# A change to a kernel

A Trainium2 kernel in raw Bass. Each change is traced through the code before it is run; then its result is given, and at the end why.

## The inputs

From the reference program:

~~~python
D_MODEL = 1024
BATCH = 1
SEQ = 2048
DEPTH = 1
DEC_BATCH = 8
DEC_SEQ = 4
PAST_LEN = 4096
PAGE_SIZE = 128
HEAD_DIM = 64
D_ATT = D_MODEL // 2
N_HEADS = D_ATT // HEAD_DIM
N_KV_HEADS = 2
IDX_HEADS = 4
IDX_DIM = 64
TOPK_MAX = 256
Q_BLOCK = 128
N_BUCKETS = 32
MAX_DISTANCE = 128
D_SSD = D_MODEL - D_ATT
SSD_HEAD_DIM = 64
SSD_HEADS = D_SSD // SSD_HEAD_DIM
SSD_GROUPS = 2
D_STATE = 64
CONV_W = 4
CONV_DIM = D_SSD + 2 * SSD_GROUPS * D_STATE
SSD_CHUNK = 128
N_EXPERT_GROUPS = 4
EXPERTS_PER_GROUP = 8
N_EXPERTS = N_EXPERT_GROUPS * EXPERTS_PER_GROUP
TOP_K_INNER = 2
D_EXPERT = D_MODEL // 2
ROW_BLOCK = 128
EPS = 1e-6
SPLIT_SIZES = (D_ATT, N_KV_HEADS * HEAD_DIM, N_KV_HEADS * HEAD_DIM, IDX_HEADS * IDX_DIM, IDX_DIM, IDX_HEADS, D_SSD, CONV_DIM, SSD_HEADS)
IN_DIM = D_ATT + 4 * N_KV_HEADS * HEAD_DIM // 2 + IDX_HEADS * IDX_DIM + IDX_DIM + IDX_HEADS + D_SSD + CONV_DIM + SSD_HEADS
kernel_name = 'hymba_dsa_ssd_hier_moe_step'
~~~

The reference program's inputs, by name, type and shape:

~~~text
x_prompt: float32 [1, 2048, 1024]
x_sample: float32 [8, 4, 1024]
cache_k: float32 [1, 320, 128, 2, 64]
cache_v: float32 [1, 320, 128, 2, 64]
cache_kidx: float32 [1, 320, 128, 64]
state_conv: float32 [1, 8, 3, 768]
state_ssm: float32 [1, 8, 8, 64, 64]
page_table: int32 [8, 32]
rel_bias: float32 [32, 8]
norm1_w: float32 [1, 1024]
w_in: float32 [1, 1024, 2380]
conv_w: float32 [1, 4, 768]
conv_b: float32 [1, 768]
dt_bias: float32 [1, 8]
a_log: float32 [1, 8]
d_skip: float32 [1, 8]
ssd_norm_w: float32 [1, 512]
w_out: float32 [1, 1024, 1024]
norm2_w: float32 [1, 1024]
w_router_group: float32 [1, 1024, 4]
b_router_group: float32 [1, 4]
w_router_expert: float32 [1, 1024, 32]
b_router_expert: float32 [1, 32]
w_gate: float32 [1, 32, 1024, 512]
w_up: float32 [1, 32, 1024, 512]
w_down: float32 [1, 32, 512, 1024]
norm_f_w: float32 [1024]
~~~

## The kernel

This version passes the check below. Parts that the changes do not touch are left out, as marked.

~~~python
from contextlib import ExitStack
import numpy as np
import concourse.bass as bass
from concourse import mybir
F32 = mybir.dt.float32
I32 = mybir.dt.int32
U32 = mybir.dt.uint32
BF16 = mybir.dt.bfloat16
ALU = mybir.AluOpType
ACT = mybir.ActivationFunctionType
AX = mybir.AxisListType
ds = bass.ds
P = 128
D = 1024
KD = D // P
SEQ = 2048
DEC_B, DEC_T = 8, 4
DEC = DEC_B * DEC_T
TOK = SEQ + DEC
# ... lines 20 to 24 left out
HD = 64
HEADS, KVH, IDXH = 8, 2, 4
TOPK = 256
SSD_H, SSD_G, STATE = 8, 2, 64
CONV_DIM = 768
CT = CONV_DIM // P
XBC0, Z0, DT0 = 1604, 1092, 2372
IN_DIM = 2380
NEXP = 32
# ... lines 34 to 38 left out
BR = 64
MAXBLK = 98
GROUP = 4
GW = GROUP * P
NG = TILES // GROUP
BUCKETS = 32
BITS = 31
FREE = 2
# ... lines 47 to 55 left out
def constants():
# ... lines 57 to 63 left out
    same = d[:, None] // DEC_T == d[None, :] // DEC_T
# ... lines 65 to 95 left out
    cols, at = {}, 0
# ... lines 97 to 104 left out
ROWK = 8
PER = P * ROWK // PAGE
MG = NPAGE // PER
PSEG = PAST // MG
SEG = PSEG + DEC_T
def picks():
# ... lines 111 to 123 left out
    cols, at = {}, 0
# ... lines 125 to 128 left out
PICK, PK = picks()
SHIFTS = np.arange(BITS - 1, -1, -1)
BITROW = np.ascontiguousarray(np.broadcast_to(np.concatenate([1 << SHIFTS, [0], SHIFTS, [0]]).astype(np.int32), (P, 2 * (BITS + 1))))
class Alloc:
    def __init__(self, nc, stage):
        self.nc, self.stage, self.ctx, self.sems = nc, stage, ExitStack(), []
# ... lines 135 to 145 left out
    def sem(self, name):
        sem = self.nc.alloc_semaphore(name=f"{self.stage}_{name}")
        self.sems.append(sem)
        return sem
    def block(self):
        return self.ctx.enter_context(self.nc.Block())
def bc(ap, shape):
    return ap.to_broadcast(list(shape))
# ... lines 154 to 156 left out
def load_down(sp, io, buf, e, sem):
    sp.dma_start(buf[:], io["w_down"][0, e].rearrange("(k p) f -> p k f", p=P)).then_inc(sem, 16)
def project(nc, io, keep):
    with Alloc(nc, "pj") as a:
        w = a.sb("w", [P, KD, IN_DIM])
        x = a.sb("x", [P, GROUP, D])
        junk = keep["xs"][:, 0:D]
        xT = a.sb("xT", [P, KD, GW])
        stage = a.sb("stage", [P, 2, GW])
        qis = a.sb("qis", [P, 2, GW])
        xst = a.sb("xst", [P, 2, 3 + GW])
        halo = a.sb("halo", [P, CT, 3])
        act = a.sb("act", [P, 2, GW])
        rows = a.sb("rows", [P, GROUP, P])
        zst = a.sb("zst", [P, 2, 512])
        n1 = a.sb("n1", [P, KD])
        cw = a.sb("cw", [P, CT, 5])
        ssq = a.sb("ssq", [P, GROUP])
        ms = a.sb("ms", [P, GROUP])
        rstd = a.sb("rstd", [P, GROUP])
# ... lines 177 to 184 stand in the diff
        ub, xb, cand, took = (a.sb(n, [P, GROUP], I32) for n in ("ub", "xb", "cand", "took"))
        lo16, hi16 = a.sb("lo16", [P, SHARE], I32), a.sb("hi16", [P, SHARE], I32)
        cnt, lim, need, low = (a.sb(n, [P, GROUP]) for n in ("cnt", "lim", "need", "low"))
        zero = a.sb("zero", [P, 1])
        rb, rb31 = a.sb("rb", [BUCKETS, HEADS]), a.sb("rb31", [BUCKETS, HEADS])
        rl = U[:, 0:IDXH * 512].rearrange("p (h n) -> p h n", h=IDXH)
        hits = [U[:, n * (MASKN // 2):(n + 1) * (MASKN // 2)].bitcast(BF16) for n in range(GROUP)]
        eq, cum = U[:, 0:MASKN], U[:, MASKN:2 * MASKN]
        vec = U[:, 0:HEADS * 384].rearrange("p (h c) -> p h c", c=384)
        rbb = sc[0:BUCKETS, 0:HEADS * P].rearrange("p (h c) -> p h c", c=P)
        tp = [a.ps(f"tp{n}") for n in range(2)]
# ... lines 196 to 217 stand in the diff
            return at, at + BESIDE[g][m]
        def steps_rows(g, s):
            at = sum(BESIDE[g]) + sum(ROWS[g][0:s])
# ... lines 221 to 226 stand in the diff
        def row_of(h, s):
            at = sum(keys(h, j) for j in range(s))
            return sc[:, at:at + keys(h, s)]
        def blocks_before(h, s, kc):
            return GROUP * sum(range(1, h + 1)) + s * (h + 1) + kc
        def width(h, s, kc):
            return GW if kc < h else P * (s + 1)
# ... lines 234 to 238 left out
        def _(sp):
            for s in range(GROUP):
                sp.dma_start(x[:, s, :], xp[0, s * P:(s + 1) * P, :]).then_inc(x_in[s], 16)
            sp.dma_start(rb[:], io["rel_bias"]).then_inc(par_in, 16)
# ... lines 243 to 249 stand in the diff
            sp.dma_start(bits_i[:], io["bitrow"]).then_inc(bits_in, 16)
            for k in range(KD):
                sp.dma_start(w[:, k, Z0:IN_DIM], io["w_in"][0, k * P:(k + 1) * P, Z0:IN_DIM]).then_inc(w_b, 16)
# ... lines 253 to 255 left out
            def store_masks(h):
                for s in range(GROUP):
                    sp.wait_ge(mask_ok, GROUP * h + s + 1)
                    sp.dma_start(io["mask"][GROUP * h + s][:, 0:keys(h, s)], row_of(h, s)).then_inc(mask_st, 16)
            for g in range(NG):
# ... lines 261 to 271 left out
                t0 = g * GW
                for m in range(4):
                    sp.wait_ge(cm_free, FREE + use_chunk(g, m) + 1)
                    sp.dma_start(io["qT"][m][:, t0:t0 + GW], stage[:, m % 2, :]).then_inc(st_out[m % 2], 16)
                if g + 1 == NG:
                    sp.wait_ge(cm_free, FREE + use_chunk(g, 6) + 1)
                    for m in range(2):
                        sp.dma_start(io["qiT"][m][:, t0:t0 + GW], qis[:, m, :]).then_inc(qi_st, 16)
                for m in range(CT):
                    sp.wait_ge(silud, CT * g + m + 1)
                    sp.dma_start(io["xactT"][m, :, t0:t0 + GW], act[:, m % 2, :]).then_inc(act_out[m % 2], 16)
                for s in range(GROUP):
                    n = g * GROUP + s
                    r0 = n * P
                    sp.wait_ge(rw_free, FREE + n + 1)
                    sp.dma_start(io["k_prompt"].rearrange("l b t g d -> (l b t) (g d)")[r0:r0 + P, :], rows[:, s, :]).then_inc(row_out_st[s], 16)
                    sp.dma_start(io["v_prompt"].rearrange("l b t g d -> (l b t) (g d)")[r0:r0 + P, :], keep["V"][:, n, :]).then_inc(row_out_st[s], 16)
                    sp.dma_start(io["kidx_prompt"].rearrange("l b t d -> (l b t) d")[r0:r0 + P, :], kid[:, s, :]).then_inc(row_out_st[s], 16)
                    sp.wait_ge(z_free, FREE + n + 1)
                    sp.dma_start(io["z"][r0:r0 + P, :], zst[:, s % 2, :]).then_inc(z_out[s % 2], 16)
# ... lines 292 to 306 stand in the diff
                sp.wait_ge(act_out[i], 16 * CT // 2 * NG)
                sp.wait_ge(z_out[i], 16 * 2 * NG)
            for s in range(GROUP):
                sp.wait_ge(row_out_st[s], 48 * NG)
            sp.wait_ge(qi_st, 32)
# ... lines 312 to 314 left out
        def _(pool):
            pool.memset(half[:], -0.5)
            pool.memset(halo[:], 0.0).then_inc(powd, 1)
# ... lines 318 to 324 left out
            def conv(g, m):
                n = CT // 2 * g + m // 2
                here, dst = xst[:, m % 2, :], act[:, m % 2, :]
# ... lines 328 to 336 left out
                for j in range(1, 4):
                    pool.tensor_scalar(tap[:], here[:, j:j + GW], cw[:, m, j:j + 1], None, ALU.mult)
                    pool.drain()
                    ins = pool.tensor_tensor(dst, dst, tap[:], ALU.add)
# ... lines 341 to 352 left out
        def _(v):
# ... lines 354 to 356 left out
            v.wait_ge(par_in, 16 * 3)
            v.tensor_tensor(rb[:], rb[:], rb31[:], ALU.subtract)
            v.drain()
            v.tensor_copy(rbb, bc(rb[:].unsqueeze(2), [BUCKETS, HEADS, P])).then_inc(rb_ok, 1)
            v.sem_inc(xt_ready, FREE)
            v.sem_inc(rw_free, FREE)
# ... lines 363 to 365 left out
            def turned_out(g, parts, subs):
                for s in range(subs):
                    for hf in range(2):
                        v.wait_ge(turned, 2 * (g * GROUP + s) + hf + 1)
# ... lines 370 to 381 stand in the diff
                v.tensor_copy(here[:, 0:3], halo[:, m, :])
                v.wait_ge(cm_free, FREE + use_chunk(g, 8 + m) + 1)
                v.drain()
# ... lines 385 to 391 stand in the diff
                    v.wait_ge(row_out_st[s], 48 * (n // GROUP))
                src = rw[s % 2]
                v.tensor_copy(rows[0:parts, s, :], src[0:parts, 0:128])
                v.tensor_copy(keep["V"][0:parts, n, :], src[0:parts, 128:256])
# ... lines 396 to 406 stand in the diff
                    wd = width(h, s, kc)
                    dst = row[:, GW * kc:GW * kc + wd]
                    v.drain()
                    if kc == h:
                        if s:
                            v.memset(dst[:, 0:P * s], 0.0)
                        v.tensor_scalar(dst[:, P * s:wd], keep["before"], LOW, None, ALU.mult)
                    for hd in range(IDXH):
                        weight = keep["widx"][:, GROUP * h + s, hd:hd + 1]
                        v.drain()
                        v.wait_ge(relu_ok, IDXH * blocks_before(h, s, kc) + hd + 1)
                        if kc < h and hd == 0:
# ... lines 419 to 439 left out
            def steps(h, k0, k1):
                for k in range(k0, k1):
                    v.scalar_tensor_tensor(cand[:], ub[:], bits_i[:, k:k + 1], xb[:], ALU.bitwise_or, ALU.bitwise_xor)
                    v.drain().then_inc(cand_ok, 1)
                    count(h, by_vector(h), ALU.is_lt)
                    v.drain()
                    v.wait_ge(acnt_ok, BITS * h + k + 1)
                    v.tensor_tensor(took[:], cnt[:], lim[:], ALU.is_le)
                    v.drain()
                    shift = bits_i[:, BITS + 1 + k:BITS + 2 + k]
                    v.scalar_tensor_tensor(ub[:], took[:], shift, ub[:], ALU.logical_shift_left, ALU.bitwise_or)
                    v.drain()
            def masks(h):
                mine = slice(by_scalar(h)[0], GROUP)
                part = slice(0, GROUP - mine.start)
                v.tensor_tensor(cand[:], ub[:], xb[:], ALU.bitwise_xor)
                v.drain()
                count(h, by_scalar(h), ALU.is_gt)
                v.drain()
                v.tensor_scalar(took[:, mine], cnt[:, mine], float(TOPK), None, ALU.is_ge)
                v.tensor_scalar(lo16[:, part], ub[:, mine], 0xFFFF, None, ALU.bitwise_and)
                v.tensor_scalar(hi16[:, part], ub[:, mine], 16, None, ALU.logical_shift_right)
                v.drain()
                v.tensor_tensor(lo16[:, part], lo16[:, part], took[:, mine], ALU.add)
                v.drain()
                v.tensor_scalar(took[:, mine], lo16[:, part], 16, None, ALU.logical_shift_right)
                v.tensor_scalar(lo16[:, part], lo16[:, part], 0xFFFF, None, ALU.bitwise_and)
                v.drain()
                v.tensor_tensor(hi16[:, part], hi16[:, part], took[:, mine], ALU.add)
                v.drain()
                v.tensor_scalar(hi16[:, part], hi16[:, part], 16, None, ALU.logical_shift_left)
                v.drain()
                v.tensor_tensor(ub[:, mine], hi16[:, part], lo16[:, part], ALU.bitwise_or)
                v.drain()
                v.tensor_tensor(cand[:, mine], ub[:, mine], xb[:, mine], ALU.bitwise_xor)
                if h == 0:
                    v.memset(cand[:, 0:TOPK // P].bitcast(F32), -3.0e38)
                v.drain()
                count(h, range(GROUP), ALU.is_gt)
                v.tensor_scalar(low[:], cand[:].bitcast(F32), 0.5 * LOW, None, ALU.max)
                v.drain()
                v.tensor_scalar(need[:], cnt[:], -1.0, float(TOPK), ALU.mult, ALU.add)
                v.drain()
                for s in range(GROUP):
                    n = keys(h, s)
                    drop_mask(v, row_of(h, s), cand[:, s:s + 1].bitcast(F32), need[:, s:s + 1], low[:, s:s + 1],
                              eq[:, 0:n], cum[:, 0:n], bc(zero[:], [P, n])).then_inc(mask_ok, 1)
            means(0, P, GROUP)
            turned_out(0, P, GROUP)
            for h in range(HEADS):
                v.wait_ge(vec_ok, h + 1)
                v.tensor_copy(vec[:, h, :], zp[h % 2][:, 0:384]).then_inc(vec_cp, 1)
            v.wait_ge(bits_in, 16 * 6)
            for g in range(NG):
# ... lines 494 to 499 stand in the diff
                        index_scores(h, s)
                    sign(h)
                for m in range(14):
                    if g:
# ... lines 504 to 537 stand in the diff
            act_e.wait_ge(normed, 1)
            act_e.sem_inc(cm_free, FREE)
            act_e.sem_inc(z_free, FREE)
            def squares(g, parts, subs):
                for s in range(subs):
                    act_e.drain()
                    act_e.wait_ge(x_in[s], 16 * g + 16)
# ... lines 545 to 570 stand in the diff
                        act_e.wait_ge(conved_p if m % 2 else conved_v, q // 2)
# ... lines 572 to 582 stand in the diff
                if n >= 2:
                    act_e.wait_ge(z_out[s % 2], 16 * (n // 2))
                act_e.activation(zst[:, s % 2, :], zp[s % 2][:], ACT.Copy).then_inc(z_free, 1)
            def positive(h, s, kc):
                b = blocks_before(h, s, kc)
                for hd in range(IDXH):
                    act_e.wait_ge(idx_ok, IDXH * b + hd + 1)
                    if b:
                        act_e.wait_ge(sc_ok, IDXH * (b - 1) + hd + 1)
                    bank = (rw if hd < 2 else zp)[hd % 2]
                    act_e.activation(rl[:, hd, 0:width(h, s, kc)], bank[:, 0:width(h, s, kc)], ACT.Relu).then_inc(relu_ok, 1)
            def steps(h, k0, k1):
                for k in range(k0, k1):
                    act_e.wait_ge(cand_ok, BITS * h + k + 1)
                    for s in by_scalar(h):
                        act_e.activation(hits[s][:, 0:keys(h, s)], row_of(h, s), ACT.Sign, bias=cand[:, s:s + 1].bitcast(F32),
                                         scale=-1.0, accum_out=cnt[:, s:s + 1])
                    act_e.drain().then_inc(acnt_ok, 1)
            squares(0, P, GROUP)
            for g in range(NG):
# ... lines 603 to 616 stand in the diff
                    if g:
                        steps(h, *steps_beside(g, m))
                silu(g, CT - 2)
                silu(g, CT - 1)
                if g + 1 < NG:
                    squares(g + 1, P, GROUP)
                for s in range(GROUP):
                    z_copy(g * GROUP + s, s)
                    if g:
                        steps(h, *steps_rows(g, s))
# ... lines 627 to 642 stand in the diff
            ident = keep["ident"]
            def turn(n, s, parts):
                pe.wait_ge(normed, n + 2)
                for hf in range(2):
                    pe.wait_ge(xt_ready, 2 * n + hf + 1)
                    for k in range(4):
                        mm = pe.transpose(tp[hf][:, k * P:k * P + parts], x[0:parts, s, (4 * hf + k) * P:(4 * hf + k + 1) * P],
                                          ident[0:parts, 0:parts])
                    mm.then_inc(turned, 1)
            def chan_cols(m):
# ... lines 653 to 656 left out
                return ({4: 512, 5: 768, 6: 768 + P}.get(m, XBC0 + (m - 8) * P),), P
            def chunk(g, m, width_, k0=0, k1=KD):
                u = use_chunk(g, m)
                starts, cols = chan_cols(m)
                if k0 == 0:
                    pe.wait_ge(cm_free, u + 1)
                for k in range(k0, k1):
                    for n, c0 in enumerate(starts):
                        mm = pe.matmul(cm[u % 2][cols * n:cols * n + cols, 0:width_], w[:, k, c0:c0 + cols], xT[:, k, 0:width_],
                                       start=(k == 0), stop=(k == KD - 1))
                if k1 == KD:
                    mm.then_inc(cm_done, 1)
            def index_products(h, s, kc):
                wd = width(h, s, kc)
                b = blocks_before(h, s, kc)
                for h0 in (0, 2):
                    if b:
                        pe.wait_ge(relu_ok, IDXH * (b - 1) + h0 + 2)
                    for hd in (h0, h0 + 1):
                        hs = slice(HD * (hd % 2), HD * (hd % 2) + HD)
                        bank = (rw if hd < 2 else zp)[hd % 2]
                        pe.matmul(bank[:, 0:wd], qis[hs, hd // 2, P * s:P * s + P], keep["kiT"][hs, GW * kc:GW * kc + wd],
                                  start=True, stop=True).then_inc(idx_ok, 1)
            def token_major(n, s, parts):
                pe.wait_ge(rw_free, n + 1)
                for c0, c1, o in ((512, 768, 0), (1024, Z0, 256), (DT0, IN_DIM, 324)):
                    for k in range(KD):
                        mm = pe.matmul(rw[s % 2][0:parts, o:o + c1 - c0], xT[:, k, s * P:s * P + parts], w[:, k, c0:c1],
                                       start=(k == 0), stop=(k == KD - 1))
                mm.then_inc(rw_done, 1)
                pe.wait_ge(z_free, n + 1)
# ... lines 688 to 698 stand in the diff
                    pe.wait_ge(vec_cp, h - 1)
                pe.matmul(zp[h % 2][:, 0:384], rbb[:, h, :], keep["bucket_prompt"][0:BUCKETS, :], start=True, stop=True).then_inc(vec_ok, 1)
                if h == 1:
                    for s in range(GROUP):
                        turn(s, s, P)
            for g in range(NG):
# ... lines 705 to 707 left out
                pe.wait_ge(xt_ready, (g + 1) * (2 * GROUP) + FREE)
                if g:
                    pe.wait_ge(rw_free, FREE + GROUP * g)
# ... lines 711 to 716 stand in the diff
                    blocks = blocks_beside(g, m)
                    chunk(g, CHUNKS[m], GW, 0, KD // 2)
# ... lines 719 to 725 stand in the diff
                    pe.wait_ge(relu_ok, IDXH * blocks_before(g, 0, 0))
# ... lines 727 to 748 stand in the diff
        H2 = SSD_H // SSD_G
        ones = a.sb("ones", [P, P])
        after = a.sb("after", [P, P])
# ... lines 752 to 771 left out
        xw = a.sb("xw", [P, SSD_H, HD])
        xD = a.sb("xD", [P, SSD_H, HD])
        brow = a.sb("brow", [P, P])
        dec = a.sb("dec", [P, SSD_H, P])
# ... lines 776 to 781 left out
        S = a.sb("S", [P, H2, HD])
# ... lines 783 to 785 left out
        par_in, xa_in, z_in = a.sem("par_in"), [a.sem(f"xa_in{n}") for n in range(2)], [a.sem(f"z_in{n}") for n in range(2)]
# ... lines 787 to 869 left out
        def _(v):
# ... lines 871 to 873 left out
            v.tensor_copy(ident_b[:], keep["ident"])
# ... lines 875 to 877 left out
            v.tensor_tensor(vv[:], keep["dtr"][:], bc(dtb[:].unsqueeze(1), full), ALU.add)
# ... lines 879 to 908 left out
            def scale(c):
# ... lines 910 to 916 left out
            def chunk(j, b, more):
                c = 2 * j + b
                per = lambda t: bc(t[:, ds(c, 1), :].squeeze(1).unsqueeze(2), hd)
                v.wait_ge(brow_ok, c + 1)
                for n in range(2):
                    v.wait_ge(dec_ok, 2 * c + n + 1)
                    g3 = bc(pb[:, P + n * P:2 * P + n * P].unsqueeze(1), [P, 4, P])
                    v.tensor_tensor(dec[:, 4 * n:4 * n + 4, :], dec[:, 4 * n:4 * n + 4, :], g3, ALU.mult).then_inc(w_ok, 1)
                v.wait_ge(yo_ok, c + 1)
                v.tensor_tensor(y[:], pyo[:].rearrange("p (h d) -> p h d", d=HD), per(eacs), ALU.mult)
                for g in range(2):
                    gs = slice(HD * g, HD * g + HD)
                    v.tensor_tensor(S[gs], S[gs], bc(cdec[gs, ds(c, 1), H2 * g:H2 * g + H2].squeeze(1).unsqueeze(2), [HD, H2, HD]), ALU.mult)
                v.drain()
                v.tensor_tensor(y[:], y[:], xD[:], ALU.add)
                v.wait_ge(st_ok, c + 2)
                v.tensor_tensor(S[:], S[:], pst[:, 0:256].rearrange("p (h d) -> p h d", d=HD), ALU.add).then_inc(s_new, 1)
                v.drain()
                v.wait_ge(yd_ok, c + 2)
                v.tensor_tensor(y[:], y[:], pyd[:].rearrange("p (h d) -> p h d", d=HD), ALU.add)
                v.drain()
                v.wait_ge(silu_ok, c + 1)
                v.tensor_tensor(y[:], y[:], zc[:, b, :].rearrange("p (h d) -> p h d", d=HD), ALU.mult).then_inc(y_raw, 1)
                if more:
                    scale(c + 1)
                v.wait_ge(sq_ok, 2 * c + 2)
                v.tensor_scalar(ms[:], ssq[:], 1.0 / 256, EPS, ALU.mult, ALU.add).then_inc(ms_ok, 1)
                v.wait_ge(pow_ok, c + 1)
                v.wait_ge(y_stored, c + 1)
                for g in range(2):
                    ins = v.scalar_tensor_tensor(yo_sb[:, b, 256 * g:256 * g + 256], y[:, 4 * g:4 * g + 4, :].rearrange("p h d -> p (h d)"),
                                                 rstd[:, g:g + 1], normw[:, 256 * g:256 * g + 256], ALU.mult, ALU.mult)
                ins.then_inc(y_ok, 1)
                v.drain()
# ... lines 951 to 957 left out
        def _(pe):
            ident = keep["ident"]
# ... lines 960 to 1013 left out
def ssd_sample(nc, io, keep):
    with Alloc(nc, "sd") as a:
# ... lines 1016 to 1021 left out
        S = a.sb("S", [P, B8, 256])
# ... lines 1023 to 1028 left out
        dec = a.sb("dec", [R, SSD_H, R])
        cdec = a.sb("cdec", [P, B8, SSD_H])
        acs, rest, wend, eacs = (a.sb(n, [R, SSD_H]) for n in ("acs", "rest", "wend", "eacs"))
        xdt, xw, xD, y = (a.sb(n, [R, SSD_H, HD]) for n in ("xdt", "xw", "xD", "y"))
# ... lines 1033 to 1035 left out
        par_in, raw_in, prep_v, smalls, sums, rows_ok, seg_ok, s_turned, s_copied, exps, segexp, scaled, w_ok, yo_ok, yd_ok, st_ok, s_new, y_raw, sq_ok, ms_ok, pow_ok, y_ok, o_turned, o_copied, stored = (
            a.sem(n) for n in ("par_in", "raw_in", "prep_v", "smalls", "sums", "rows_ok", "seg_ok", "s_turned", "s_copied", "exps", "segexp",
                               "scaled", "w_ok", "yo_ok", "yd_ok", "st_ok", "s_new", "y_raw", "sq_ok", "ms_ok", "pow_ok", "y_ok", "o_turned",
                               "o_copied", "stored"))
        block = a.block()
        cd = keep["dec"]
        upto, same, nafter, inb = cd[0:R, 0:R], cd[0:R, R:2 * R], cd[0:R, 2 * R:3 * R], cd[0:R, 3 * R:3 * R + B8]
        dt, dA = keep["dt"][0:R, TILES, :], keep["dA"][0:R, TILES, :]
        xd = keep["xactd"]
# ... lines 1045 to 1086 left out
        def _(v):
# ... lines 1088 to 1124 left out
            for n in range(4):
                ins = v.tensor_tensor(S[:, 2 * n:2 * n + 2, :], S[:, 2 * n:2 * n + 2, :], tb[n][:].rearrange("p (b q) -> p b q", q=256), ALU.add)
# ... lines 1127 to 1132 left out
            v.tensor_tensor(y[:], y[:], keep["zd"][:].rearrange("p (h d) -> p h d", d=HD), ALU.mult).then_inc(y_raw, 1)
# ... lines 1134 to 1136 left out
            for g in range(2):
                ins = v.scalar_tensor_tensor(yo[:, 256 * g:256 * g + 256], y[:, 4 * g:4 * g + 4, :].rearrange("p h d -> p (h d)"),
# ... lines 1139 to 1141 left out
        def _(pe):
            ident = keep["ident"]
# ... lines 1144 to 1189 left out
PSEG = PAST // 4
SEG = PSEG + DEC_T
def score_sample(nc, io, keep):
    with Alloc(nc, "ss") as a:
        B, T = DEC_B, DEC_T
# ... lines 1195 to 1198 left out
        kid = a.sb("kid", [P, B, MG, ROWK * HD])
# ... lines 1200 to 1246 left out
            v.tensor_scalar(idx[:].rearrange("p b m -> p (b m)"), pts[:], float(PAGE // ROWK), pick[:, PK["row"][0]:PK["row"][1]], ALU.mult, ALU.add).then_inc(sm["idx_ok"], 1)
# ... lines 1248 to 1254 left out
                    v.tensor_copy(qib[HD * half:HD * half + HD, :, T * h:T * h + T], keep["qiTd"][hs, h // 2, :].rearrange("p (b t) -> p b t", t=T))
# ... lines 1256 to 1274 left out
        def _(pe):
            ident = keep["ident"]
            def shift(b):
                at = PK["shift"][0] + T * (B - 1 - b)
# ... lines 1279 to 1352 left out
def attend_prompt(nc, io, keep):
    with Alloc(nc, "ap") as a:
# ... lines 1355 to 1363 left out
        L = a.sb("L", [P, 2, 2, SEQ])
        PT = a.sb("PT", [P, 2, SEQ])
        zero = a.sb("zero", [P, 1])
        last = a.sb("last", [P, 2, 2, 512])
# ... lines 1368 to 1372 left out
        R = a.sb("R", [P, 512])
# ... lines 1374 to 1384 left out
        par_in, bias_in, relu_ok, sc_ok, near_ok, masked = (a.sem(n) for n in ("par_in", "bias_in", "relu_ok", "sc_ok", "near_ok", "masked"))
# ... lines 1386 to 1396 left out
        def row_of(s):
            at = sum(keys(j) for j in range(s))
# ... lines 1399 to 1401 left out
        def pieces(i):
            n = P * (i + 1)
            first = n % 512 or 512
            return [(0, first)] + [(o, 512) for o in range(first, n, 512)]
        def blocks(i):
            n = P * (i + 1)
            return [(o, min(512, n - o)) for o in range(0, n, 512)]
        def index_block(n):
            s, kc = n // NG, n % NG
# ... lines 1411 to 1460 left out
        def _(pool):
# ... lines 1462 to 1488 left out
            def scale(i):
# ... lines 1490 to 1513 left out
        def _(s_):
# ... lines 1515 to 1522 left out
            def count(step):
                s_.wait_ge(cand_ok, step + 1)
                for i in range(MINE, GROUP):
                    s_.activation(hits[i][:, 0:keys(i)], row_of(i), ACT.Sign, bias=cand[:, i:i + 1].bitcast(F32),
                                  scale=-1.0, accum_out=cnt[:, i:i + 1])
# ... lines 1528 to 1573 left out
                    v.tensor_scalar(dst[:, P * s:w], keep["before"], LOW, None, ALU.mult)
# ... lines 1575 to 1790 left out
def attend_sample(nc, io, keep):
    with Alloc(nc, "as") as a:
        B, T = DEC_B, DEC_T
        R = HEADS * T
        K = a.sb("K", [P, 2, MG, ROWK * P])
        V = a.sb("V", [P, 2, MG, ROWK * P])
        KT = a.sb("KT", [P, PAST])
        L = a.sb("L", [P, SEG])
# ... lines 1799 to 1924 left out
                    v.tensor_copy(qbd[gs, :, g, c, :], keep["qTd"][gs, c, :].rearrange("p (b t) -> p b t", t=T))
# ... lines 1926 to 1979 left out
            def masks(b):
                if b:
                    pe.wait_ge(sm["exp_ok"], b)
                    pe.wait_ge(sm["o_ok"], b)
                for i in range(2):
                    pe.matmul(SB[:, i, :], msel[:, b, :], x[:, 512 * i:512 * i + 512], start=True, stop=False)
                pe.matmul(M[:, 0:T], msel[:, b, :], x[:, PSEG:SEG], start=True, stop=False)
# ... lines 1987 to 2078 left out
        tp = [a.ps(f"tp{n}") for n in range(2)]
# ... lines 2080 to 2281 left out
            v.tensor_copy(keep["blocks"][0:1, 1:NEXP + 1], incl[0:1, :])
# ... lines 2283 to 2345 left out
        rows = a.sb("rows", [P, MAXBLK + 1], I32)
        cur = a.sb("cur", [P, 1], I32)
        xg = a.sb("xg", [P, D // 2])
        xT = a.sb("xT", [P, 4, 2, BR])
# ... lines 2350 to 2354 left out
        tp, pgu, ph, py = a.ps("tp"), a.ps("pgu"), a.ps("ph"), a.ps("py")
# ... lines 2356 to 2518 left out
        par_in, mixed, sq_ok, ms_ok, pow_ok, o_ok = (a.sem(n) for n in ("par_in", "mixed", "sq_ok", "ms_ok", "pow_ok", "o_ok"))
# ... lines 2520 to 2602 left out
def trunk_step(nc, io, stages=99):
# ... lines 2604 to 2607 left out
    io["blocks"] = nc.dram_tensor("blocks", (1, NEXP + 1), I32).ap()
    with Alloc(nc, "keep") as a:
        keep = {
            "const": a.sb("const", [P, CONST.shape[1]]),
            "kT": a.sb("kT", [P, TOK]), "kiT": a.sb("kiT", [P, TOK]), "V": a.sb("V", [P, TILES + 1, P]),
            "widx": a.sb("widx", [P, TILES + 1, IDXH]), "dtr": a.sb("dtr", [P, TILES + 1, SSD_H]),
            "xactd": a.sb("xactd", [P, CT, DEC]), "qTd": a.sb("qTd", [P, 4, DEC]), "qiTd": a.sb("qiTd", [P, 2, DEC]),
            "zd": a.sb("zd", [DEC, 512]), "dt": a.sb("dt", [P, TILES + 1, SSD_H]), "dA": a.sb("dA", [P, TILES + 1, SSD_H]),
# ... lines 2616 to 2622 left out
        for k, (c0, c1) in CCOL.items():
# ... lines 2624 to 2657 left out
    io, arrays = {}, {}
# ... lines 2659 to 2661 left out
        io[name] = nc.dram_tensor(f"in_{name}", arr.shape, _mybir.dt.from_np(arr.dtype), kind="ExternalInput").ap()
    for name, arr in (("const", CONST), ("pick", PICK), ("bitrow", BITROW)):
        arrays[f"in_{name}"] = arr
        io[name] = nc.dram_tensor(f"in_{name}", arr.shape, _mybir.dt.from_np(arr.dtype), kind="ExternalInput").ap()
    for name, shape in OUTPUTS:
        io[name] = nc.dram_tensor(f"out_{name}", shape, _mybir.dt.float32, kind="ExternalOutput").ap()
# ... lines 2668 to 2670 left out
~~~

## The check

Each version is built for the chip and then run in the instruction-level simulator with its race detector on. The run must end, and the outputs must be finite and agree with the reference within bounds. A version can fail by a data race, a semaphore race, a deadlock, NaN or inf, wrong values, a read of memory that it has not written, or a refusal by the build. The simulator fills memory that was never written with NaN and refuses most reads of bytes that still belong to an earlier tile. The race detector takes semaphore waits and drains, with what follows from them, as order. Queue order serves between TensorE's matmuls and transposes, except in the row-tile case below; on another engine it does not order a compute instruction's write after an earlier compute instruction's read, whatever the distance. It also counts as data races, when nothing orders them, two engines on one PSUM bank and 32-partition quadrant, reads included; two matmuls from different row tiles of one tiling mode into one bank and quadrant; and two Pool instructions in which different Q7 cores both read or both write the same 16 partitions, the cores being counted from each operand's start partition. A wait on an engine's compute instruction covers its earlier compute instructions. Most reads of SBUF or PSUM bytes last written under another tensor's name are refused, padding included.

## Change 1, to the kernel above

~~~diff
--- before.py
+++ after.py
@@ -177,8 +177,9 @@
         half = a.sb("half", [P, GROUP])
         kid = a.sb("kid", [P, GROUP, HD])
         tap = a.sb("tap", [P, GW])
-        xdec = tap[:, 0:CT * 7 * DEC_B].rearrange("p (m n) -> p m n", m=CT)
-        xtail, ctail, scst = x[0:DEC, 2, 0:CONV_DIM], x[0:3, 1, 0:CONV_DIM], x[0:3 * DEC_B, 3, 0:CONV_DIM]
+        xdec = tap[:, 0:CT * 7 * DEC_B].rearrange("p (m b j) -> p m b j", m=CT, j=7)
+        dk, ctail, scst = x[:, 2, 0:CONV_DIM], x[0:3 * CT, 1, 0:P], x[0:3 * DEC_B, 3, 0:CONV_DIM]
+        dprod = x[:, 1, 2 * P:2 * P + CT * DEC].rearrange("p (m b t) -> p m b t", m=CT, t=DEC_T)
         sc = a.sb("sc", [P, MASKW])
         U = a.sb("U", [P, 2 * MASKN])
         bits_i = a.sb("bits_i", [P, 2 * (BITS + 1)], I32)
@@ -196,22 +197,22 @@
         cm = [a.ps(f"cm{n}") for n in range(2)]
         rw = [a.ps(f"rw{n}") for n in range(2)]
         zp = [a.ps(f"zp{n}") for n in range(2)]
-        w_a, w_b, par_in, sc_in, bits_in = (a.sem(n) for n in ("w_a", "w_b", "par_in", "sc_in", "bits_in"))
+        w_q, w_a, w_b, par_in, sc_in, bits_in = (a.sem(n) for n in ("w_q", "w_a", "w_b", "par_in", "sc_in", "bits_in"))
         x_in = [a.sem(f"x_in{s}") for s in range(GROUP)]
         names = ("sq", "mean", "powd", "normed", "turned", "xt_ready", "cm_done", "cm_free", "conved_v", "conved_p", "silud", "rw_done", "rw_free",
-                 "z_done", "z_free", "st_turned", "st_copied", "raw_done", "raw_free", "last_out", "qi_st")
+                 "z_done", "z_free", "st_turned", "st_copied", "d_done", "d_copied", "d_turned", "d_act", "d_conv", "tail_t", "tail_ok", "last_out", "qi_st")
         (sq, mean, powd, normed, turned, xt_ready, cm_done, cm_free, conved_v, conved_p, silud, rw_done, rw_free,
-         z_done, z_free, st_turned, st_copied, raw_done, raw_free, last_out, qi_st) = (a.sem(n) for n in names)
+         z_done, z_free, st_turned, st_copied, d_done, d_copied, d_turned, d_act, d_conv, tail_t, tail_ok, last_out, qi_st) = (a.sem(n) for n in names)
         st_out, act_out, z_out = ([a.sem(f"{n}{i}") for i in range(2)] for n in ("st_out", "act_out", "z_out"))
         row_out_st = [a.sem(f"row_st{s}") for s in range(GROUP)]
         rb_ok, vec_ok, vec_cp, skew_w, idx_ok, relu_ok = (a.sem(n) for n in ("rb_ok", "vec_ok", "vec_cp", "skew_w", "idx_ok", "relu_ok"))
         sc_ok, cand_ok, acnt_ok, mask_ok, mask_st = (a.sem(n) for n in ("sc_ok", "cand_ok", "acnt_ok", "mask_ok", "mask_st"))
         block = a.block()
         xp, xs = io["x_prompt"], io["x_sample"]
-        CHUNKS = (0, 1, 2, 3, 4, 7, 5, 6, 8, 9, 10, 11, 12, 13)
+        CHUNKS = (0, 1, 2, 3, 4, 7, 8, 5, 6, 9, 10, 11, 12, 13)
         def use_chunk(g, m):
             return 14 * g + CHUNKS.index(m)
-        BESIDE = {1: [0, 0] + [3] * 10 + [1, 0], 2: [0] * 4 + [2] * 10, 3: [0] * 6 + [2, 1] * 4}
+        BESIDE = {1: [0, 0] + [3] * 10 + [1, 0], 2: [0] * 4 + [2] * 10, 3: [0] * 7 + [2, 1, 2, 2, 1, 2, 2]}
         ROWS = {1: [0, 0, 0, 0], 2: [4, 4, 3, 0], 3: [3, 3, 3, 3]}
         def steps_beside(g, m):
             at = sum(BESIDE[g][0:m])
@@ -221,6 +222,8 @@
             return at, at + ROWS[g][s]
         def blocks_beside(g, m):
             every = [(s, kc) for s in range(GROUP) for kc in range(g)]
+            if g + 1 == NG:
+                return every[3 * (m - 3):3 * (m - 3) + 3] if m >= 3 else []
             return every[2 * m:2 * m + 2]
         def keys(h, s):
             return GW * h + P * (s + 1)
@@ -243,7 +246,9 @@
             sp.dma_start(rb31[:], io["rel_bias"][BUCKETS - 1:BUCKETS, :].to_broadcast([BUCKETS, HEADS])).then_inc(par_in, 16)
             sp.dma_start(n1[:], io["norm1_w"][0].rearrange("(k p) -> p k", p=P), allow_slow_non_contiguous=True).then_inc(par_in, 16)
             for k in range(KD):
-                sp.dma_start(w[:, k, 0:Z0], io["w_in"][0, k * P:(k + 1) * P, 0:Z0]).then_inc(w_a, 16)
+                sp.dma_start(w[:, k, 0:512], io["w_in"][0, k * P:(k + 1) * P, 0:512]).then_inc(w_q, 16)
+            for k in range(KD):
+                sp.dma_start(w[:, k, 512:Z0], io["w_in"][0, k * P:(k + 1) * P, 512:Z0]).then_inc(w_a, 16)
             for j in range(4):
                 sp.dma_start(cw[:, :, j], io["conv_w"][0, j].rearrange("(m p) -> p m", p=P), allow_slow_non_contiguous=True).then_inc(bits_in, 16)
             sp.dma_start(cw[:, :, 4], io["conv_b"][0].rearrange("(m p) -> p m", p=P), allow_slow_non_contiguous=True).then_inc(bits_in, 16)
@@ -292,15 +297,14 @@
                 if g == 1:
                     store_masks(0)
             n = NG * GROUP
-            sp.wait_ge(rw_free, FREE + n + 1)
-            sp.dma_start(io["k_sample"].rearrange("l b t g d -> (l b t) (g d)"), rows[0:DEC, 0, :]).then_inc(last_out, 16)
-            sp.dma_start(io["v_sample"].rearrange("l b t g d -> (l b t) (g d)"), keep["V"][0:DEC, n, :]).then_inc(last_out, 16)
-            sp.dma_start(io["kidx_sample"].rearrange("l b t d -> (l b t) d"), kid[0:DEC, 0, :]).then_inc(last_out, 16)
-            sp.wait_ge(raw_free, 2)
-            sp.dma_start(io["conv_prompt"][0, 0], ctail).then_inc(last_out, 16)
-            sp.wait_ge(raw_free, 4)
+            sp.wait_ge(tail_ok, 1)
+            sp.dma_start(io["conv_prompt"][0, 0].rearrange("j (m c) -> m j c", m=CT), ctail).then_inc(last_out, 16)
+            sp.wait_ge(d_copied, 5)
+            sp.dma_start(io["k_sample"].rearrange("l b t g d -> (l b t) (g d)"), dk[DEC:2 * DEC, 0:P]).then_inc(last_out, 16)
+            sp.dma_start(io["v_sample"].rearrange("l b t g d -> (l b t) (g d)"), dk[DEC:2 * DEC, P:2 * P]).then_inc(last_out, 16)
+            sp.dma_start(io["kidx_sample"].rearrange("l b t d -> (l b t) d"), dk[DEC:2 * DEC, 512:512 + HD]).then_inc(last_out, 16)
             for b in range(DEC_B):
-                sp.dma_start(io["conv_sample"][0, b], xtail[b * DEC_T + 1:(b + 1) * DEC_T, :]).then_inc(last_out, 16)
+                sp.dma_start(io["conv_sample"][0, b], dk[3 * DEC + b * DEC_T + 1:3 * DEC + (b + 1) * DEC_T, :]).then_inc(last_out, 16)
             sp.wait_ge(last_out, 16 * (4 + DEC_B))
             for i in range(2):
                 sp.wait_ge(st_out[i], 16 * 2 * NG)
@@ -370,12 +374,6 @@
                         v.tensor_tensor(xT[:, 4 * hf:4 * hf + 4, s * P:s * P + parts],
                                         tp[hf][:].rearrange("p (k t) -> p k t", t=P)[:, :, 0:parts],
                                         bc(n1[:, 4 * hf:4 * hf + 4].unsqueeze(2), [P, 4, parts]), ALU.mult).then_inc(xt_ready, 1)
-            def taps(m, src, dst):
-                v.tensor_scalar(dst, src(0), cw[:, m, 0:1], cw[:, m, 4:5], ALU.mult, ALU.add)
-                for j in range(1, 4):
-                    v.drain()
-                    ins = v.scalar_tensor_tensor(dst, src(j), cw[:, m, j:j + 1], dst, ALU.mult, ALU.add)
-                ins.then_inc(conved_v, 1)
             def conv(g, m):
                 n = CT // 2 * g + m // 2
                 here = xst[:, m % 2, :]
@@ -385,7 +383,12 @@
                 v.tensor_copy(halo[:, m, :], here[:, GW:GW + 3])
                 if n:
                     v.wait_ge(act_out[m % 2], 16 * n)
-                taps(m, lambda j: here[:, j:j + GW], act[:, m % 2, :])
+                dst = act[:, m % 2, :]
+                v.tensor_scalar(dst, here[:, 0:GW], cw[:, m, 0:1], cw[:, m, 4:5], ALU.mult, ALU.add)
+                for j in range(1, 4):
+                    v.drain()
+                    ins = v.scalar_tensor_tensor(dst, here[:, j:j + GW], cw[:, m, j:j + 1], dst, ALU.mult, ALU.add)
+                ins.then_inc(conved_v, 1)
             def row_out(n, s, parts):
                 v.wait_ge(rw_done, n + 1)
                 if n >= GROUP:
@@ -396,11 +399,6 @@
                 v.tensor_copy(kid[0:parts, s, :], src[0:parts, 256:320])
                 v.tensor_scalar(keep["widx"][0:parts, n, :], src[0:parts, 320:324], 0.0625, None, ALU.mult)
                 v.tensor_copy(keep["dtr"][0:parts, n, :], src[0:parts, 324:332]).then_inc(rw_free, 1)
-            def raw_out(n):
-                v.wait_ge(raw_done, n + 1)
-                dst = ctail if n < 2 else xtail
-                rws = 3 if n < 2 else DEC
-                v.tensor_copy(dst[:, (n % 2) * 384:(n % 2) * 384 + 384], zp[n % 2][0:rws, 0:384]).then_inc(raw_free, 1)
             def index_scores(h, s):
                 row = row_of(h, s)
                 for kc in range(h + 1):
@@ -494,6 +492,8 @@
                 h = g - 1
                 if g:
                     turned_out(g, P, GROUP)
+                    if g == 3:
+                        masks(h - 1)
                     if h:
                         v.wait_ge(mask_st, 16 * GROUP * h)
                     for s in range(GROUP):
@@ -504,34 +504,53 @@
                         steps(h, *steps_beside(g, m))
                     if m in (9, 11, 13):
                         conv(g, m - 9)
+                if g == 1:
+                    masks(h)
                 if g + 1 < NG:
                     means(g + 1, P, (g + 2) * GROUP)
                 for s in range(GROUP):
-                    if g == 1 and s == 0:
-                        masks(h)
                     row_out(g * GROUP + s, s, P)
                     if g:
                         steps(h, *steps_rows(g, s))
-                if g == 2:
-                    masks(h)
-            raw_out(0)
-            raw_out(1)
-            xw = xdec.rearrange("p m (b j) -> p m b j", j=7)
-            for m in range(CT):
-                v.wait_ge(st_turned, m + 1)
-                v.tensor_copy(xw[:, m, :, 0:3], zp[m % 2][:, 0:24].rearrange("p (b j) -> p b j", j=3)).then_inc(st_copied, 1)
+            v.wait_ge(conved_p, CT // 2 * NG)
+            v.wait_ge(tail_t, 1)
+            v.tensor_copy(ctail, cm[0][0:3 * CT, 0:P]).then_inc(tail_ok, 1)
+            v.wait_ge(st_turned, 1)
+            v.tensor_copy(xdec[:, :, :, 0:3], cm[1][:, 0:CT * 3 * DEC_B].rearrange("p (m b j) -> p m b j", m=CT, j=3)).then_inc(st_copied, 1)
             means(NG, DEC, NG * GROUP + 1)
             last = sum(BESIDE[NG - 1]) + sum(ROWS[NG - 1])
             steps(NG - 2, last, last + 2)
             turned_out(NG, DEC, 1)
-            steps(NG - 2, last + 2, BITS)
-            for m in range(CT):
-                v.wait_ge(cm_free, FREE + use_chunk(NG, 8 + m) + 1)
-                v.drain()
-                taps(m, lambda j: xw[:, m, :, j:j + DEC_T], keep["xactd"][:, m, :].rearrange("p (b t) -> p b t", t=DEC_T))
-            row_out(NG * GROUP, 0, DEC)
-            raw_out(2)
-            raw_out(3)
+            steps(NG - 2, last + 2, last + 4)
+            n = NG * GROUP
+            v.wait_ge(d_done, 1)
+            v.tensor_copy(dk[DEC:2 * DEC, 0:512], rw[0][DEC:2 * DEC, :])
+            v.tensor_copy(dk[3 * DEC:P, 0:512], rw[0][3 * DEC:P, :]).then_inc(d_copied, 1)
+            v.wait_ge(d_done, 2)
+            v.tensor_copy(keep["V"][0:DEC, n, :], rw[0][DEC:2 * DEC, P:2 * P])
+            v.tensor_scalar(keep["widx"][0:DEC, n, :], rw[1][DEC:2 * DEC, HD:HD + IDXH], 0.0625, None, ALU.mult)
+            v.tensor_copy(keep["dtr"][0:DEC, n, :], rw[1][2 * DEC:3 * DEC, 0:SSD_H])
+            v.tensor_copy(dk[3 * DEC:P, 512:CONV_DIM], rw[1][3 * DEC:P, 0:256]).then_inc(d_copied, 1)
+            v.tensor_copy(dk[DEC:2 * DEC, 512:512 + HD], rw[1][DEC:2 * DEC, 0:HD])
+            v.tensor_copy(dk[DEC:2 * DEC, 512 + HD:512 + 2 * HD], rw[1][DEC:2 * DEC, 0:HD])
+            v.drain().then_inc(d_copied, 1)
+            v.wait_ge(d_turned, 2)
+            v.tensor_copy(xdec[:, :, :, 3:7], zp[1][:, 0:CT * DEC].rearrange("p (m b t) -> p m b t", m=CT, t=DEC_T))
+            v.drain()
+            xd = keep["xactd"][:].rearrange("p m (b t) -> p m b t", t=DEC_T)
+            each = [P, CT, DEC_B, DEC_T]
+            def tap_of(j):
+                return bc(cw[:, :, j:j + 1].unsqueeze(3), each)
+            v.tensor_tensor(xd, xdec[:, :, :, 0:DEC_T], tap_of(0), ALU.mult)
+            v.drain()
+            v.tensor_tensor(xd, xd, tap_of(4), ALU.add)
+            for j in range(1, 4):
+                v.drain()
+                v.tensor_tensor(dprod, xdec[:, :, :, j:j + DEC_T], tap_of(j), ALU.mult)
+                v.drain()
+                v.tensor_tensor(xd, xd, dprod, ALU.add)
+            v.drain().then_inc(d_conv, 1)
+            steps(NG - 2, last + 4, BITS)
             masks(NG - 2)
         @block.scalar
         def _(act_e):
@@ -545,26 +564,21 @@
                     act_e.activation(junk[0:parts, :], x[0:parts, s, :], ACT.Square, accum_out=ssq[0:parts, s:s + 1]).then_inc(sq, 1)
             def evac(g, m):
                 u = use_chunk(g, m)
-                dec = g == NG
-                width_ = DEC if dec else GW
-                t0 = SEQ if dec else GW * g
+                t0 = GW * g
                 act_e.wait_ge(cm_done, u + 1)
-                src = cm[u % 2][:, 0:width_]
+                src = cm[u % 2][:]
                 scale = 1.0
                 if m < 4:
                     scale = HD ** -0.5
-                    dst = keep["qTd"][:, m, :] if dec else stage[:, m % 2, :]
-                    if not dec and 2 * g + m // 2:
+                    dst = stage[:, m % 2, :]
+                    if 2 * g + m // 2:
                         act_e.wait_ge(st_out[m % 2], 16 * (2 * g + m // 2))
                 elif m == 4:
-                    dst = keep["kT"][:, t0:t0 + width_]
+                    dst = keep["kT"][:, t0:t0 + GW]
                 elif m < 7:
-                    dst = keep["qiTd"][:, m - 5, :] if dec else qis[:, m - 5, :]
+                    dst = qis[:, m - 5, :]
                 elif m == 7:
-                    dst = keep["kiT"][:, t0:t0 + width_]
-                elif dec:
-                    dst = xdec[:, m - 8, :].rearrange("p (b j) -> p b j", j=7)[:, :, 3:7]
-                    src = src.rearrange("p (b t) -> p b t", t=DEC_T)
+                    dst = keep["kiT"][:, t0:t0 + GW]
                 else:
                     q = CT * g + m - 8
                     if q >= 2:
@@ -572,11 +586,8 @@
                     dst = xst[:, m % 2, 3:3 + GW]
                 act_e.activation(dst, src, ACT.Copy, scale=scale).then_inc(cm_free, 1)
             def silu(g, m):
-                if g == NG:
-                    act_e.wait_ge(conved_v, CT // 2 * NG + m + 1)
-                else:
-                    act_e.wait_ge(conved_p if m % 2 else conved_v, CT // 2 * g + m // 2 + 1)
-                buf = keep["xactd"][:, m, :] if g == NG else act[:, m % 2, :]
+                act_e.wait_ge(conved_p if m % 2 else conved_v, CT // 2 * g + m // 2 + 1)
+                buf = act[:, m % 2, :]
                 act_e.activation(buf, buf, ACT.Silu).then_inc(silud, 1)
             def z_copy(n, s):
                 act_e.wait_ge(z_done, n + 1)
@@ -603,14 +614,14 @@
                 h = g - 1
                 if g == 1:
                     act_e.wait_ge(skew_w, 16 * HEADS)
-                if h > 0:
-                    act_e.wait_ge(mask_ok, GROUP * h)
                 for m in range(14):
                     blocks = blocks_beside(g, m)
+                    if h > 0 and (0, 0) in blocks:
+                        act_e.wait_ge(mask_ok, GROUP * h)
                     for s, kc in blocks[0:1]:
                         positive(h, s, kc)
                     evac(g, CHUNKS[m])
-                    for s, kc in blocks[1:2]:
+                    for s, kc in blocks[1:]:
                         positive(h, s, kc)
                     if m >= 10:
                         silu(g, m - 10)
@@ -627,16 +638,20 @@
             squares(NG, DEC, 1)
             last = sum(BESIDE[NG - 1]) + sum(ROWS[NG - 1])
             steps(NG - 2, last, last + 2)
-            for m in CHUNKS[0:8]:
-                evac(NG, m)
-            act_e.wait_ge(st_copied, CT)
-            for m in range(CT):
-                evac(NG, 8 + m)
-            steps(NG - 2, last + 2, BITS)
-            for m in range(CT):
-                silu(NG, m)
-            act_e.wait_ge(z_done, NG * GROUP + 1)
-            act_e.activation(keep["zd"][:], zp[0][0:DEC, :], ACT.Copy).then_inc(z_free, 1)
+            steps(NG - 2, last + 2, last + 4)
+            n = NG * GROUP
+            act_e.wait_ge(d_done, 1)
+            act_e.activation(dk[0:DEC, 0:512].rearrange("p (m g d) -> p g m d", g=2, d=HD), rw[0][0:DEC, :].rearrange("p (g m d) -> p g m d", g=2, d=HD), ACT.Copy,
+                             scale=HD ** -0.5).then_inc(d_copied, 1)
+            act_e.activation(keep["zd"][:], rw[0][2 * DEC:3 * DEC, :], ACT.Copy).then_inc(d_copied, 1)
+            act_e.wait_ge(d_turned, 1)
+            act_e.activation(keep["qTd"][:], zp[0][:, 0:4 * DEC].rearrange("p (m t) -> p m t", t=DEC), ACT.Copy)
+            act_e.activation(keep["kT"][:, SEQ:TOK], zp[0][:, 4 * DEC:5 * DEC], ACT.Copy)
+            act_e.activation(keep["qiTd"][:], zp[0][:, 5 * DEC:7 * DEC].rearrange("p (m t) -> p m t", t=DEC), ACT.Copy)
+            act_e.activation(keep["kiT"][:, SEQ:TOK], zp[0][:, 7 * DEC:8 * DEC], ACT.Copy).then_inc(d_act, 1)
+            act_e.wait_ge(d_conv, 1)
+            act_e.activation(keep["xactd"][:], keep["xactd"][:], ACT.Silu).then_inc(d_act, 1)
+            steps(NG - 2, last + 4, BITS)
         @block.tensor
         def _(pe):
             pe.wait_ge(keep["const_in"], keep["const_n"])
@@ -688,11 +703,6 @@
                 for k in range(KD):
                     mm = pe.matmul(zp[s % 2][0:parts, :], xT[:, k, s * P:s * P + parts], w[:, k, Z0:XBC0], start=(k == 0), stop=(k == KD - 1))
                 mm.then_inc(z_done, 1)
-            def raw_xbc(n, t0, t1):
-                for k in range(KD):
-                    c = XBC0 + (n % 2) * 384
-                    mm = pe.matmul(zp[n % 2][0:t1 - t0, 0:384], xT[:, k, t0:t1], w[:, k, c:c + 384], start=(k == 0), stop=(k == KD - 1))
-                mm.then_inc(raw_done, 1)
             pe.wait_ge(rb_ok, 1)
             for h in range(HEADS):
                 if h >= 2:
@@ -711,6 +721,8 @@
                     pe.wait_ge(z_free, FREE + GROUP * g)
                 for m in range(14):
                     if g == 0 and m == 0:
+                        pe.wait_ge(w_q, 16 * KD)
+                    if g == 0 and m == 4:
                         pe.wait_ge(w_a, 16 * KD)
                     if g == 0 and m == 8:
                         pe.wait_ge(w_b, 16 * KD)
@@ -719,7 +731,7 @@
                     for s, kc in blocks[0:1]:
                         index_products(g - 1, s, kc)
                     chunk(g, CHUNKS[m], GW, KD // 2, KD)
-                    for s, kc in blocks[1:2]:
+                    for s, kc in blocks[1:]:
                         index_products(g - 1, s, kc)
                 pe.wait_ge(vec_cp, HEADS)
                 if g:
@@ -727,22 +739,34 @@
                 for s in range(GROUP):
                     token_major(g * GROUP + s, s, P)
             n = NG * GROUP
-            pe.wait_ge(z_free, FREE + n)
-            raw_xbc(0, GW - 3, GW)
-            raw_xbc(1, GW - 3, GW)
+            pe.wait_ge(cm_free, FREE + 14 * NG)
+            pe.wait_ge(conved_v, CT // 2 * NG)
+            pe.wait_ge(conved_p, CT // 2 * NG)
+            pe.transpose(cm[0][0:3 * CT, 0:P], halo[:].rearrange("p m j -> p (m j)"), ident).then_inc(tail_t, 1)
             pe.wait_ge(sc_in, 16)
             for m in range(CT):
-                pe.wait_ge(raw_free, m + 1) if m < 2 else pe.wait_ge(st_copied, m - 1)
-                pe.transpose(zp[m % 2][:, 0:3 * DEC_B], scst[:, m * P:(m + 1) * P], ident[0:3 * DEC_B, 0:3 * DEC_B]).then_inc(st_turned, 1)
+                mm = pe.transpose(cm[1][:, 3 * DEC_B * m:3 * DEC_B * (m + 1)], scst[:, m * P:(m + 1) * P], ident[0:3 * DEC_B, 0:3 * DEC_B])
+            mm.then_inc(st_turned, 1)
             turn(n, 0, DEC)
             pe.wait_ge(xt_ready, 2 * n + 2 + FREE)
-            for m in CHUNKS:
-                chunk(NG, m, DEC)
-            pe.wait_ge(st_copied, CT)
-            token_major(n, 0, DEC)
-            pe.wait_ge(z_free, FREE + n + 1)
-            raw_xbc(2, 0, DEC)
-            raw_xbc(3, 0, DEC)
+            pe.wait_ge(rw_free, FREE + n)
+            pe.wait_ge(z_free, FREE + n)
+            for bank, runs in ((0, ((0, 512), (512, 1024), (Z0, XBC0), (XBC0, XBC0 + 512))), (1, ((1024, Z0), (DT0, IN_DIM), (XBC0 + 512, DT0)))):
+                first = 4 - len(runs)
+                for k in range(KD):
+                    for t, (c0, c1) in enumerate(runs, first):
+                        mm = pe.matmul(rw[bank][DEC * t:DEC * t + DEC, 0:c1 - c0], xT[:, k, 0:DEC], w[:, k, c0:c1], start=(k == 0), stop=(k == KD - 1))
+                mm.then_inc(d_done, 1)
+            pe.wait_ge(d_copied, 5)
+            def turn_sample(out, at, t, c):
+                q = slice(DEC * t, DEC * t + DEC)
+                return pe.transpose(out[:, DEC * at:DEC * at + DEC], dk[q, c:c + P], ident[q, q])
+            for i, (t, c) in enumerate([(0, P * m) for m in range(4)] + [(1, 0), (1, 256), (1, 384), (1, 512)]):
+                mm = turn_sample(zp[0], i, t, c)
+            mm.then_inc(d_turned, 1)
+            for m in range(CT):
+                mm = turn_sample(zp[1], m, 3, P * m)
+            mm.then_inc(d_turned, 1)
 def ssd_prompt(nc, io, keep):
     with Alloc(nc, "sp") as a:
         NC = TILES
~~~

### Trace

1. Hunks in order.
- Views: `xdec` 4-D in `tap`; `dk` = `x[:, 2, 0:768]`, `ctail` = `x[0:18, 1, 0:128]`, `dprod` = `x[:, 1, 256:448]`.
- Semaphores: adds `w_q`, `d_*`, `tail_t`, `tail_ok`; drops `raw_done`, `raw_free`. `CHUNKS` moves chunk 8 to position 6; `BESIDE[3]` respaced.
- `blocks_beside`: three blocks a trip at g=3.
- SP: `w` columns 0:512 on `w_q`, 512:1092 on `w_a`.
- SP tail: stores from `ctail` and `dk`.
- Vector: `taps` inlined, `raw_out` removed, `masks` moved, new sample tail on `cm`, `rw`, `zp[1]`.
- Scalar: `evac` and `silu` lose the sample case; `mask_ok` wait moved; new tail on `rw[0]`, `zp[0]`.
- Tensor: `w_q` wait at m=0, `w_a` at m=4, `w_b` still at m=8; new tail of matmuls and transposes.

2. Weight waits against the new `CHUNKS`, g=0. The loop calls `chunk(g, CHUNKS[m], ...)`, and `chan_cols` gives `XBC0 + (m - 8) * P` for chunks 8 to 13.
- m=0..3: chunks 0..3, behind `w_q` ≥ 128. Their columns are chosen in lines 653 to 656, left out, as are those of chunk 7.
- m=4: chunk 4, column 512, behind `w_a` ≥ 128.
- m=6: `CHUNKS[6]` = 8, so the matmuls read `w[:, k, 1604:1732]`, k=0..7.
- m=7, 8: chunks 5, 6, columns 768 and 896, under `w_a`.

Columns 1604:1732 are written by `sp.dma_start(w[:, k, Z0:IN_DIM], ...).then_inc(w_b, 16)`, range 1092:2380. The wait is `if g == 0 and m == 8: pe.wait_ge(w_b, 16 * KD)`, and m is the position. In the old order position 8 was chunk 8; now chunk 8 runs two positions ahead of the wait. Does another wait cover it? Before m=6 TensorE has waited on `const_in`, `rb_ok`, `vec_cp`, `normed`, `xt_ready`, `w_q`, `w_a`, `cm_free`. No printed line on any other engine waits on `w_b`; `bits_in` counts other DMAs. The Trainium skill, "DMA: Bandwidth & Descriptors", states that only the full completion count means all of a DMA's data landed, and that placing two dependent DMAs on the same queue or engine is not a substitute for waiting on the first one's semaphore. Lines 705 to 707 are left out. On the printed lines no wait on `w_b` precedes the reads at g=0, m=6 of what eight DMAs write into `w`; whether another count covers those writes is not settled here, so this is a possible data race.

3. Index blocks and `qis`. g=1: 4 blocks at m=0,1. g=2: 8 blocks at m=0..3. g=3: 12 blocks, `every[0:3]` at m=3 through `every[9:12]` at m=6, empty after. `qis` is overwritten by chunks 5, 6 at m=7, 8; those `evac` calls wait `cm_done` of matmuls issued after the last `index_products`, so the wait covers the reads. Both engines use `blocks[1:]`, so `idx_ok` and `relu_ok` counts match.

4. Step counts, `BITS` = 31. g=1: 31 + 0. g=2: 20 + 11 = 31. g=3: 2+1+2+2+1+2+2 = 12, rows 12, `last` = 24; tail 24:26, 26:28, 28:31 on both engines. Totals agree.

5. Moved `masks`. `masks(1)` now runs at g=3 after `turned_out`, after all 31 `acnt_ok` waits of h=1. It writes `eq`, `cum` in `U`, which `rl` shares. ScalarE waits `mask_ok` ≥ 8 where `(0, 0) in blocks`, m=3 at g=3 and ≥ 4 at m=0 for g=2, ahead of the first `positive`. The `mask_st` ≥ 128 wait needs `store_masks(1)`, whose call lies in lines left out. `masks(0)` moves ahead of `means(2)` and needs only steps finished by m=12. No cycle among printed lines.

6. Early `evac` of chunk 8. q = 6g; for g=1 it waits `conved_v` ≥ 3, for g=3 ≥ 9, both from the previous group's `conv` at m=13. VectorE's `conv(g, 0)` waits `cm_free` through `use_chunk`, which follows the new order: 2 + 14g + 6 + 1. `xst` slot 0 is next written by chunk 10, behind `conved_v` ≥ 3g+1. Closed by those waits.

7. Tail into `cm`. TensorE waits `cm_free` ≥ 58 (2 + 56 evacuations), `conved_v` ≥ 12, `conved_p` ≥ 12, then transposes `halo` [128, 18] into `cm[0][0:18]`. Six transposes fill `cm[1][:, 0:144]`, all from partitions 0:24, one row tile. VectorE reads behind `tail_t` and `st_turned`, in separate banks, and its write into `tap` follows `conved_p` ≥ 12.

8. Sample matmuls. After `rw_free` ≥ 18 and `z_free` ≥ 18, bank 0 takes four 512-wide runs at partitions 0, 32, 64, 96; bank 1 takes widths 68, 8, 256 at t=1..3. The groups interleave over k with `start=(k == 0)` each. The Trainium skill, "PSUM — Partial Sum Buffer", states that groups in different quadrants of one bank are independent; each run owns one quadrant. Readers of `rw[0]`: VectorE 32:64 and 96:128, ScalarE 0:32 and 64:96, disjoint quadrants. `rw[1]` is read only after `d_done` ≥ 2, within the written widths (0:68, 0:8, 0:256). `d_copied` gets 3 increments from VectorE and 2 from ScalarE; both waits ask for 5, the total, so no partial count satisfies them.

9. `turn_sample` into `zp[0]`. i=0..3 take `dk[0:32, ...]` with `ident[0:32, 0:32]`; i=4..7 take `dk[32:64, ...]` with `ident[32:64, 32:64]`. All eight write `zp[0][:, 32*i:32*i+32]`, all 128 partitions of one bank. The Trainium skill, "TensorE: Matmul & The Clock Gate", states that the row tile comes from the operands' start partition, so i=3 is row tile 0 and i=4 is row tile 32. Between them the loop holds no wait or drain; the only increment is `d_turned` after i=7. The check excludes queue order across row tiles and counts such a pair in one bank and quadrant as a race. This is a data race. The six transposes from partitions 96:128 go to `zp[1]`, another bank, one row tile.

10. Bytes read in the tail. `dk[32:64]` columns 0:512 and 512:640 are written before the drained increment; transposes read up to 640. `dk[96:128]` is written over 0:768. `xdec` gets j 0:3 from `cm[1]` and 3:7 from `zp[1][:, 0:192]`, with drains before the taps. `dprod` does not overlap `ctail` (0:128), which SP may still be reading. `last_out` gets 1 + 3 + 8 = 12 DMAs, matching `16 * (4 + DEC_B)`. The `conv_prompt` store pairs a [6, 3, 128] destination with an [18, 128] source, equal element counts; on whether the build accepts the differing shapes, the Trainium skill does not say.

11. Weighing. No printed line shows a refusal at build or a cycle of waits. One data race stands for certain, the row-tile pair in `zp[0]` near the end, fully printed and present on every schedule; chunk 8 reading `w[:, :, 1604:1732]` at g=0, m=6 ahead of the `w_b` wait is a possible one and, if it is one, met first. If the reads of `w` ran before the DMAs landed, they could be reported as unwritten memory, the lesser chance. The forecast is a data race.

Verdict before the run: it fails with a data race (chance of passing: 3 in 100).

### Result

The version failed with a data race.

~~~text
PsumBankConflict: PSUM bank conflict (core 0): PE WRITE(pj_zp0) and the earlier PE WRITE(pj_zp0) both use PSUM bank 6, partitions 0-31, and nothing orders them: the earlier instruction is PE instruction #1427 and engine PE is only synchronized with PE instructions through #1423. PSUM collision: two Tensor Engine matmuls from different row tiles (stationary operands at SBUF partitions 0 and 32, tiling mode 32x128) write the same PSUM bank quadrant (partitions 0-127 and 0-127) without ordering. The PE array runs different row tiles of one tiling mode concurrently; on trn2 this is NRT error 1004 (PSUM_COLLISION) at 4 or more fp32 columns per matmul and silently wrong sums at 1-2 columns.
Prior Instruction I-5094 :  PE Matmult out=[dt.float32@pj_zp0_set+96:[[512, 128], [1, 32]]] in=[dt.float32@keep_const_set:[[1561, 32], [1, 32]], dt.float32@pj_x_set+2432:[[4096, 32], [1, 128]]] start_tensor_calc=True stop_tensor_calc=True is_transpose=True tile_size=(32, 128) tile_position=(0, 0) 
Current Instruction I-5095 :  PE Matmult out=[dt.float32@pj_zp0_set+128:[[512, 128], [1, 32]]] in=[dt.float32@keep_const_set+49984:[[1561, 32], [1, 32]], dt.float32@pj_x_set+133120:[[4096, 32], [1, 128]]] start_tensor_calc=True stop_tensor_calc=True is_transpose=True tile_size=(32, 128) tile_position=(32, 0) 
~~~

## Trying a fix

Step 9 found this fault: I-5094 is the transpose i=3 (`pj_zp0_set+96`, row tile 0) and I-5095 is i=4 (`+128`, row tile 32), in bank 6 with no wait between. A completion wait can separate them. The `w_b` wait is moved to m=6 too, ahead of step 2's early chunk 8.

~~~diff
--- before.py
+++ after.py
@@ -535,5 +535,5 @@
             v.tensor_copy(dk[DEC:2 * DEC, 512 + HD:512 + 2 * HD], rw[1][DEC:2 * DEC, 0:HD])
             v.drain().then_inc(d_copied, 1)
-            v.wait_ge(d_turned, 2)
+            v.wait_ge(d_turned, 3)
             v.tensor_copy(xdec[:, :, :, 3:7], zp[1][:, 0:CT * DEC].rearrange("p (m b t) -> p m b t", m=CT, t=DEC_T))
             v.drain()
@@ -645,5 +645,5 @@
                              scale=HD ** -0.5).then_inc(d_copied, 1)
             act_e.activation(keep["zd"][:], rw[0][2 * DEC:3 * DEC, :], ACT.Copy).then_inc(d_copied, 1)
-            act_e.wait_ge(d_turned, 1)
+            act_e.wait_ge(d_turned, 2)
             act_e.activation(keep["qTd"][:], zp[0][:, 0:4 * DEC].rearrange("p (m t) -> p m t", t=DEC), ACT.Copy)
             act_e.activation(keep["kT"][:, SEQ:TOK], zp[0][:, 4 * DEC:5 * DEC], ACT.Copy)
@@ -725,5 +725,5 @@
                     if g == 0 and m == 4:
                         pe.wait_ge(w_a, 16 * KD)
-                    if g == 0 and m == 8:
+                    if g == 0 and m == 6:
                         pe.wait_ge(w_b, 16 * KD)
                     blocks = blocks_beside(g, m)
@@ -763,4 +763,7 @@
                 return pe.transpose(out[:, DEC * at:DEC * at + DEC], dk[q, c:c + P], ident[q, q])
             for i, (t, c) in enumerate([(0, P * m) for m in range(4)] + [(1, 0), (1, 256), (1, 384), (1, 512)]):
+                if i == 4:
+                    mm.then_inc(d_turned, 1)
+                    pe.wait_ge(d_turned, 1)
                 mm = turn_sample(zp[0], i, t, c)
             mm.then_inc(d_turned, 1)
~~~

TensorE now waits for the completion of i=3 before i=4 starts, so the two row tiles are ordered. `d_turned` then counts 1, 2, 3, and ScalarE asks for 2 and VectorE for 3, so neither reads early or waits for ever. SP issues the `w_b` loads without waiting on TensorE, so the earlier wait closes no cycle. The remaining risk is a fault in the tail behind the transposes or in the left-out lines; a pass is the likelier end. Chance of passing: 85 in 100.

The patched version passed the check.

The run confirms the fault of step 9 and its cure by a completion wait; the patched version was not run on a chip. The wait gives up the overlap of trips 3 and 4. Outputs for trips 4 to 7 in another bank, such as `tp[1]`, with ScalarE reading them there, would keep it.

## Why change 1 failed

The rule comes from the message and from the Trainium skill, "PSUM — Partial Sum Buffer": two TensorE writes from different row tiles of one tiling mode collide in one bank and quadrant, and software must keep them apart. The page measures error 1004 at 4 or more fp32 columns; these transposes write 32, so a chip would be harmed too (not run).

Before the change the sample chunks contracted over all 128 partitions, and the `scst` transposes all read from partition 0.

The trace in hindsight. Step 9 found the real fault exactly, but step 11 ranked the chunk 8 reads of `w` as "met first". The failing run got past g=0, m=6 and made its first report in the tail. Step 2 rested on finding no wait on `w_b` ahead of those reads. The patched version also moved the `w_b` wait, so its pass does not show whether that was needed.

Step 5 also leaned on a left-out `store_masks(1)` call; the pass shows no deadlock. Step 10's doubt is settled: the `conv_prompt` store builds. The counts in steps 3, 4, 6, 7 and 8 recount correctly.

To carry over. When a change packs TensorE transposes or matmuls whose operands cover only some row tiles into one PSUM bank and quadrant, list each one's operand start partition. Any two of one tiling mode in different row tiles, neighbours or not, need outputs in separate banks or quadrants, or a completion wait or an explicit drain between them. A fully printed collision of this kind outranks a missing wait whose surrounding lines are left out.
